# A change to a kernel

A Trainium2 kernel in raw Bass. Each change is traced through the code before it is run; then its result is given, and at the end why.

## The inputs

From the reference program:

~~~python
D_MODEL = 1024
BATCH = 1
SEQ = 256
DEPTH = 2
CONV_CH = D_MODEL // 2
CONV_WIDTH = 31
SB_HEADS = 8
SB_HEAD_DIM = 64
SB_WIDTH = SB_HEADS * SB_HEAD_DIM
Q_BLOCK = 128
EV_IN = 2 * CONV_CH + 3 * SB_WIDTH
EV_OUT_IN = CONV_CH + SB_WIDTH
LRU_WIDTH = D_MODEL
LRU_BLOCKS = 8
LRU_BLOCK_SIZE = LRU_WIDTH // LRU_BLOCKS
LRU_CONV_WIDTH = 4
LRU_C = 8.0
N_GROUPS = 4
EXPERTS_PER_GROUP = 4
N_EXPERTS = N_GROUPS * EXPERTS_PER_GROUP
TOP_K = 2
GROUP_SCORE_K = 2
D_FF_EXPERT = 512
MOE_BLOCK = 128
N_EVEN = (DEPTH + 1) // 2
N_ODD = DEPTH // 2
EPS = 1e-6
GRID_W = 64
CTX_LEN = 256
HEAD_DIM = 64
BLOCK = 128
WINDOW = 128
A_HEADS = 4
A_KV_HEADS = 2
B_HEADS = 4
B_KV_HEADS = 2
C_HEADS = 8
C_Q_RANK = 256
C_KV_RANK = 128
C_NOPE_DIM = 64
C_ROPE_DIM = 32
C_V_DIM = 64
D_MIX = (A_HEADS + B_HEADS) * HEAD_DIM + C_HEADS * C_V_DIM
D_FF = 4 * D_MODEL
ROPE_THETA = 10000.0
NORM_EPS = 1e-6
NEG_INF = -1e30
DEEPNORM_ALPHA = (2 * DEPTH) ** 0.25
DEEPNORM_BETA = (8 * DEPTH) ** -0.25
def setup_inputs(seed=0):
    out = dict(first_inputs(seed))
    for name, value in second_inputs(seed + 1).items():
        if name != "x":
            out[name + "_2"] = value
    return out
def setup_inputs(seed=0):
    import zlib
    import numpy as np
    out = dict(_drawn_inputs(seed))
    spreads = {}
    factors = {'ev_dw_b': 3.266,
     'ev_ln_g': 3.429,
     'ev_ln_b': 5.492,
     'ev_q_g': 2.865,
     'ev_k_g': 4.342,
     'od_conv_b': 2.675,
     'od_rg_b': 8.0,
     'od_ig_b': 4.665,
     'ctx_2': 6.501,
     'c_ctx_2': 2.748,
     'b_mod_2': 7.107,
     'sink_a_2': 64.0,
     'q_norm_b_2': 8.0,
     'k_norm_b_2': 8.0,
     'mla_q_norm_2': 8.0,
     'mla_kv_norm_2': 8.0,
     'w_uq_2': 5.377,
     'w_uk_2': 5.838}
    for name, (base, spread) in spreads.items():
        noise = np.random.default_rng([zlib.crc32(name.encode()), seed]).standard_normal(out[name].shape)
        drawn = base * np.exp(spread * noise) if base else spread * noise
        out[name] = __import__('jax').numpy.asarray(drawn.astype(out[name].dtype))
    for name, factor in factors.items():
        out[name] = (out[name] * factor).astype(out[name].dtype)
    return out
~~~

## The kernel

This version passes the check below. Parts that the changes do not touch are left out, as marked.

~~~python
import math
from contextlib import ExitStack
import numpy as np
import concourse.bass as bass
from concourse import mybir
P = 128
CW = 2048
NSLOT = 8
NCHUNK = 24 * 4 + 14 + 13 + 2 * 96 + 2 * 44
CAP = 128
EPS = 1e-6
ALPHA = 4.0 ** 0.25
PARAMS = [
    ("c", 8), ("c2", 8), ("cc2", 8), ("mod_b0", 48), ("mod_b1", 48), ("b_mod0", 48), ("b_mod1", 48),
    ("mixg0", 8), ("mixg1", 8), ("ffng0", 8), ("ffng1", 8), ("dww", 124), ("dwb", 4), ("lng", 4), ("lnb", 4),
    ("evq", 1), ("evk", 1), ("odw", 32), ("odb", 8), ("rgb", 8), ("igb", 8), ("lam", 8),
    ("qn0", 1), ("qn1", 1), ("kn0", 1), ("kn1", 1), ("mq0", 2), ("mq1", 2), ("mkv0", 1), ("mkv1", 1),
    ("l1g0", 8), ("l1g1", 8), ("l1b0", 8), ("l1b1", 8), ("l2g0", 8), ("l2g1", 8), ("l2b0", 8), ("l2b1", 8),
    ("rb", 16), ("sink0", 4), ("sink1", 4), ("rw", 128),
]
POFF = {}
_o = 0
# ... lines 23 to 25 left out
NPAR = _o
CONSTS = [("ident", 128), ("ones", 128), ("blk64", 128), ("ntri", 128), ("nones", 128), ("strict", 128),
          ("iota", 256), ("win0", 128), ("win1", 128), ("rot64", 128), ("rot32", 128), ("lt", 16),
          ("cos64", 256), ("sin64", 256), ("cos32", 256), ("sin32", 256)]
COFF = {}
# ... lines 31 to 34 left out
NCON = _o
def constants():
    c = np.zeros((P, NCON), np.float32)
    def put(name, a):
        o, w = COFF[name]
        c[:a.shape[0], o:o + a.shape[1]] = a
# ... lines 41 to 66 left out
    def angles(dim):
        n = dim // 4
        inv = np.power(np.float32(10000.0), -np.arange(n, dtype=np.float32) / np.float32(n)).astype(np.float32)
        t = np.arange(256)
        row, col = (t // 64).astype(np.float32), (t % 64).astype(np.float32)
        return np.concatenate([row[:, None] * inv, col[:, None] * inv], axis=1)
# ... lines 73 to 81 left out
    def __init__(self, sem, val):
        self.sem, self.val = sem, val
class Queue:
    def __init__(self, sem):
        self.sem, self.n, self.q, self.last, self.pending = sem, 0, [], None, []
    def __call__(self, fn, *after, sig=True):
        self.q.append((self.pending + list(after), fn, sig))
        self.pending = []
        if sig:
            self.n += 1
            self.last = Tok(self.sem, self.n)
            return self.last
    def emit(self, eng):
        self.regs = None
        self.run(eng, self.q, {})
    def run(self, eng, items, seen):
        def wait(after):
            for t in after:
                if t is None:
                    continue
                if isinstance(t, (list, tuple)):
                    wait(t)
                elif seen.get(t.sem.name, 0) < t.val:
                    eng.wait_ge(t.sem, t.val)
                    seen[t.sem.name] = t.val
# ... lines 107 to 124 left out
    def __init__(self, ap, after):
        self.ap, self.after = ap, after
class Above:
    def __init__(self, limit, items, n):
        self.limit, self.items, self.n = limit, items, n
class Slot:
    def __init__(self, t):
        self.t, self.free = t, []
class Turn:
    def __init__(self, slots):
        self.slots, self.i = slots, -1
    def take(self):
        self.i = (self.i + 1) % len(self.slots)
        return self.slots[self.i]
def build(nc, d):
    F32 = mybir.dt.float32
    ALU = mybir.AluOpType
    ACT = mybir.ActivationFunctionType
    AX = mybir.AxisListType
    MUL, ADD, MAX, MIN, SUB = ALU.mult, ALU.add, ALU.max, ALU.min, ALU.subtract
    plan = []
    with ExitStack() as ctx:
        R = mybir.dt.float32r
        WORK = 24576
        big = [("HH", 8 * 512), ("work", WORK)] + [(f"ring{i}", CW) for i in range(NSLOT)]
        def sb(name, n):
            return ctx.enter_context(nc.sbuf_tensor(name, [P, n], F32))
        with ExitStack() as first:
            HHt, work, *ring = [first.enter_context(nc.sbuf_tensor(n, [P, w], F32)) for n, w in big]
        halves = {n: ctx.enter_context(nc.sbuf_tensor(n + "_halves", [P, w], R)) for n, w in big}
        XXt = sb("XX", 8 * 512)
        par = sb("par", NPAR)
        con = sb("con", NCON)
        modt = [sb(f"modt{i}", 96) for i in range(2)]
        cnt = ctx.enter_context(nc.sbuf_tensor("cnt", [P, 16], mybir.dt.int32))
        m1t = sb("m1t", 32)
        condt = sb("condt", 24)
        small = sb("small", 256)
        bank = [ctx.enter_context(nc.psum_tensor(f"bank{i}", [P, 512], F32)) for i in range(8)]
        slot_sem = [ctx.enter_context(nc.semaphore(f"s_slot{i}")) for i in range(NSLOT)]
        s_ctx = ctx.enter_context(nc.semaphore("s_ctx"))
        s_in = ctx.enter_context(nc.semaphore("s_in"))
        s_out = ctx.enter_context(nc.semaphore("s_out"))
        s_more = [ctx.enter_context(nc.semaphore(f"s_more{i}")) for i in range(4)]
        T = Queue(ctx.enter_context(nc.semaphore("s_pe")))
        V = Queue(ctx.enter_context(nc.semaphore("s_dve")))
        A = Queue(ctx.enter_context(nc.semaphore("s_act")))
        G = Queue(ctx.enter_context(nc.semaphore("s_pool")))
        XX = XXt[:, :].rearrange("p (k n) -> p k n", k=8)
        HH = HHt[:, :].rearrange("p (k n) -> p k n", k=8)
        def par_(name, i=0, n=1, rows=slice(0, P)):
            o, w = POFF[name]
            return par[rows, o + i:o + i + n]
        def con_(name, rows=slice(0, P), a=0, b=None):
            o, w = COFF[name]
            return con[rows, o + a:o + (w if b is None else b)]
        def tt(E, out, a, b, op, *after):
            return E(lambda e: e.tensor_tensor(out, a, b, op), *after)
        def ts(E, out, a, s1, s2, op0, op1, *after):
            if s2 is None:
                return E(lambda e: e.tensor_scalar(out, a, s1, None, op0), *after)
            return E(lambda e: e.tensor_scalar(out, a, s1, s2, op0, op1), *after)
        def stt(out, a, s, b, op0, op1, *after):
            return V(lambda e: e.scalar_tensor_tensor(out=out, in0=a, scalar=s, in1=b, op0=op0, op1=op1), *after)
        def cp(E, out, a, *after):
            return E(lambda e: e.tensor_copy(out, a), *after)
        def act(out, a, f, *after, scale=1.0, bias=0.0, accum=None):
            if accum is None:
                return A(lambda e: e.activation(out, a, f, bias=bias, scale=scale), *after)
            return A(lambda e: e.activation(out, a, f, bias=bias, scale=scale, accum_out=accum), *after)
        def mm(out, l, r, start, stop, *after, sig=False, skip=False):
            return T(lambda e: e.matmul(out, l, r, start=start, stop=stop, skip_group_check=skip), *after, sig=sig)
        def mms(out, pairs, *after):
            for i, (l, r) in enumerate(pairs):
                t = mm(out, l, r, i == 0, i == len(pairs) - 1, *(after if i == 0 else ()), sig=i == len(pairs) - 1)
            return t
        def tp(out, a, *after, sig=False):
            n = a.shape[0]
            return T(lambda e: e.transpose(out, a, con_("ident", slice(0, n), 0, n)), *after, sig=sig)
        def vrecip(out, a, *after):
            return V(lambda e: e.reciprocal(out, a), *after)
        def join():
            qs = (T, V, A, G)
            ends = [q.last for q in qs]
            for q in qs:
                q.pending = [t for t in ends if t is not None]
        def bc(ap, n):
            return ap.unsqueeze(1).broadcast_to([ap.shape[0], n, ap.shape[1]])
        class Chunk:
            def __init__(self, i):
                self.slot, self.released = i % NSLOT, None
                self.ready = Tok(slot_sem[self.slot], 16 * (i // NSLOT + 1))
                self.t = ring[self.slot][:, :]
            def view(self, k):
                return self.t.rearrange("p (k n) -> p k n", k=k)
        def r_(ap):
            return halves[ap.tensor.name][:, ap.offset:ap.offset + ap.shape[1]]
        def split(hi, lo, src, E, *after):
            th = act(r_(hi), src, ACT.Copy, *after)
            return [th, tt(E, r_(lo), src, r_(hi).bitcast(F32), SUB, th)]
        class Halves:
            def __init__(self, hi, lo, c):
                self.hi, self.lo, self.free = hi, lo, []
                if c is not None:
                    self.h, self.l = self.cut(c)
            def cut(self, c):
                return [r_(a).rearrange("p (k c) -> p k c", c=c) for a in (self.hi, self.lo)]
        def mm3(out, l, r, start, stop, *after, sig=False):
            mm(out, l[0], r[0], start, False, *after)
            mm(out, l[0], r[1], False, False)
            return mm(out, l[1], r[0], False, stop, sig=sig)
        class Stream:
            def __init__(self, keys, bufs, c, pool=False):
                self.keys, self.bufs, self.c, self.pool = list(keys), Turn([Slot(b) for b in bufs]), c, pool
                self.q, self.n = [], 0
                for _ in range(len(bufs) - 1):
                    self.feed()
            def feed(self):
                if not self.keys:
                    return
                ck, s = chunk(*self.keys.pop(0)), self.bufs.take()
                h = Halves(s.t, ck.t, self.c)
                self.n += 1
                h.t = split(s.t, ck.t, ck.t, G if self.pool and self.n % 3 == 0 else V, ck.ready, s.free)
                h.ck, h.s = ck, s
                self.q.append(h)
            def take(self):
                return self.q.pop(0)
            def done(self, h, t):
                h.ck.released, h.s.free = t, [t]
                self.feed()
        chunks = []
        def chunk(*key):
            plan.append(key)
            chunks.append(Chunk(len(chunks)))
            return chunks[-1]
        def above(limit, body):
            qs = (T, V, A)
            held = [(q.q, q.n) for q in qs]
            assert not any(q.pending for q in qs)
            for q in qs:
                q.q = []
            body()
            for q, (items, n) in zip(qs, held):
                items.append(Above(limit, q.q, q.n - n))
                q.last = Tok(q.sem, q.n)
                q.q = items
        banks = Turn([Slot(b) for b in bank])
        class Modulation:
            def __init__(self, which, l, conds, parts, bias, out, acc, banks):
                n = len(conds)
                self.acc, self.banks = [Slot(a) for a in acc], banks
                self.mod = modt[out][:, 0:48 * n].rearrange("p (j n) -> p j n", n=n)
                self.ends = []
                self.gen = self.parts(which, l, conds, parts, bias)
            def step(self, n=1):
                for _ in range(n):
                    next(self.gen, None)
            def end(self):
                for _ in self.gen:
                    pass
                return self.mod, self.ends
            def parts(self, which, l, conds, parts, bias):
                acc = self.acc
                for g in range(3):
# ... lines 290 to 292 left out
                    for k in range(8):
# ... lines 294 to 296 left out
                        for i in on:
# ... lines 298 to 301 left out
                            else:
                                t = stt(a.t, w, c, a.t, MUL, ADD, ck.ready, a.end)
                            a.end = t
                        ck.released = t
                        yield
                    yield
                    b = self.banks.take()
                    free = list(b.free)
                    for i in on:
                        for j in range(16):
                            t = mm(b.t[:, 16 * i + j:16 * i + j + 1], acc[i].t[:, j // 2, P * (j % 2):P * (j % 2) + P],
                                   con_("ones", b=1), True, True, acc[i].end, free, t_in, sig=j == 15)
                        acc[i].free = [t]
                        free = [tt(V, self.mod[:, 16 * g:16 * g + 16, i], b.t[:, 16 * i:16 * i + 16],
                                   par_(bias, 16 * g, 16), ADD, t)]
                        self.ends += free
                    b.free = free
                    yield
        loads = [(par[:, :], d["par"]), (con[:, :], d["con"]), (XX[:, :, 0:256], d["xT"])]
        t_in, t_ctx = Tok(s_in, 16 * len(loads)), Tok(s_ctx, 16)
        o = POFF["c"][0]
        t_c = act(condt[:, :], par[:, o:o + 24], ACT.Silu, t_in)
        cond1 = [condt[:, 0:8]]
        cond2 = [condt[:, 8:16], condt[:, 16:24]]
        sqw = work[:, 0:2048].rearrange("p (k n) -> p k n", k=8)
        rst = work[:, 2048:2304]
        std = work[:, 2304:2560]
        MW = 2560
        def rms_mod(x, gname, mod, s0, t_mod, t_x):
            ta = stt(m1t[:, 0:8], mod[:, s0 + 8:s0 + 16, 0], 1.0, par_(gname, 0, 8), ADD, MUL, t_mod)
            tq = tt(V, sqw, x, x, MUL, t_x)
            b = bank[0]
            t = mms(b[:, 0:256], [(con_("ones"), sqw[:, k, :]) for k in range(8)], tq)
            t = act(std, b[:, 0:256], ACT.Sqrt, t, scale=1.0 / 1024, bias=EPS)
            t = vrecip(rst, std, t)
            t = tt(V, sqw, x, bc(rst, 8), MUL, t)
            ends = []
            for k in range(8):
                ends.append(ts(V, HH[:, k, 0:256], sqw[:, k, :], m1t[:, k:k + 1], mod[:, s0 + k, 0:1], MUL, ADD, t, ta))
            return ends
        X1 = XX[:, :, 0:256]
        H1 = HH[:, :, 0:256]
        O1 = HH[:, :, 256:512]
        def moe(l, mod, t_h, which, ml, conds, parts, bias, out):
            w = [MW]
            def wk(n):
                w[0] += n
                return work[:, w[0] - n:w[0]]
            bR = bank[0]
            rw = par_("rw", 0, 128).rearrange("p (k e) -> p k e", k=8)
            for t2 in range(2):
                t = mms(bR[:, 16 * t2:16 * t2 + 16], [(H1[:, k, P * t2:P * t2 + P], rw[:, k, :]) for k in range(8)], t_h)
            sc, bi, top, sel, gate, mask, pq = [wk(32) for _ in range(7)]
            c1, c2 = wk(128), wk(128)
            gs, gsel, den, rden = wk(8), wk(8), wk(2), wk(2)
            g4 = lambda ap: ap.rearrange("p (g e) -> p g e", e=4)
            ge = lambda ap: ap.rearrange("p (g e f) -> p g e f", e=4, f=4)
            lt = con_("lt").rearrange("p (e f) -> p e f", e=4)
            def rank_below(out, v, n, lim, t):
                a = v.unsqueeze(2).broadcast_to([P, n, 4, 4])
                b = v.unsqueeze(3).broadcast_to([P, n, 4, 4])
                x1, x2 = ge(c1[:, 0:16 * n]), ge(c2[:, 0:16 * n])
                ta = tt(V, x1, a, b, ALU.is_gt, t)
                tb = tt(V, x2, a, b, ALU.is_equal, t)
                tb = tt(V, x2, x2, lt.unsqueeze(1).broadcast_to([P, n, 4, 4]), MUL, tb)
                tb = tt(V, x1, x1, x2, ADD, ta, tb)
                tb = V(lambda e: e.tensor_reduce(out, x1, AX.X, ADD), tb)
                return ts(V, out, out, float(lim), None, ALU.is_lt, None, tb)
            t_s = act(sc, bR[:, 0:32], ACT.Sigmoid, t)
            t_b = tt(V, bi.rearrange("p (a e) -> p a e", a=2), sc.rearrange("p (a e) -> p a e", a=2), bc(par_("rb", 0, 16), 2), ADD, t_s)
            t_t = rank_below(g4(top), g4(bi), 8, 2, t_b)
            t = tt(V, sel, bi, top, MUL, t_t)
# ... lines 374 to 381 left out
            t_gate = t
            bP = bank[1]
            mm(bP[:, 0:16], con_("strict"), mask[:, 0:16], True, True, t_m)
            mms(bP[:, 16:32], [(con_("strict"), mask[:, 16:32]), (con_("ones"), mask[:, 0:16])])
            t = mms(bP[:, 32:48], [(con_("ones"), mask[:, 0:16]), (con_("ones"), mask[:, 16:32])])
            t_pq = stt(pq, bP[:, 0:32], 1.0, mask, ADD, MUL, t)
            t_n = V(lambda e: e.tensor_reduce(den[0:1, 0:1], bP[0:1, 32:48], AX.X, MAX), t, t_d)
            t_n = cp(V, cnt[0:1, 0:4], den[0:1, 0:1].broadcast_to([1, 4]), t_n)
# ... lines 390 to 392 left out
            Y = [bank[4 + i // 2][:, 256 * (i % 2):256 * (i % 2) + 256] for i in range(8)]
            bs = Turn([Slot(bank[i]) for i in range(4)])
            for s in bs.slots:
                s.free = [t_s, t_pq, t_n]
            t_rows = []
            for a in range(2):
                for h in range(2):
                    b = bs.take()
                    for k in range(4):
                        t = tp(b.t[:, P * k:P * k + P], H1[:, 4 * h + k, P * a:P * a + P], b.free, t_h, sig=k == 3)
                    o_ = rows[:, a, 512 * h:512 * h + 512]
                    t_rows.append(act(o_, b.t[:, :], ACT.Copy, t) if h else cp(V, o_, b.t[:, :], t))
                    b.free = [t_rows[-1]]
            t_z = [V(lambda e, i=i: e.memset(bank[4 + i][:, :], 0.0)) for i in range(4)]
            k8 = lambda ap: ap.rearrange("p (k c) -> p k c", c=CAP)
            Pm, Pg = [[Slot(k8(wk(2 * CAP))) for _ in range(2)] for _ in range(2)]
            PT = [Slot(wk(256)) for _ in range(2)]
# ... lines 410 to 414 left out
            def pick(e, r, p, g):
                io = con_("iota", a=CAP * r, b=CAP * r + CAP)
                for a in range(2):
                    i = 16 * a + e
                    tg = ts(V, g.t[:, a, :], io, pq[:, i:i + 1], gate[:, i:i + 1], ALU.is_equal, MUL, t_pq, t_gate, g.free)
                for a in range(2):
                    i = 16 * a + e
                    t = ts(V, p.t[:, a, :], io, pq[:, i:i + 1], None, ALU.is_equal, None, p.free)
                return t, tg
            def spread(g, dst, tg):
                b = bs.take()
                for a in range(2):
                    t = tp(b.t[:, P * a:P * a + P], g.t[:, a, :], b.free, tg, sig=a == 1)
                g.free = [t]
                te = act(dst.t, b.t[:, 0:256], ACT.Copy, t, dst.free)
                b.free = [te]
                return te
# ... lines 432 to 444 left out
            def swiglu(b1, b3, t1, t3):
                te = act(sl.t, b1.t[:, :], ACT.Silu, t1, sl.free)
                b1.free = [te]
                te = tt(V, ag.t, sl.t, b3.t[:, :], MUL, te, t3, ag.free)
                sl.free = b3.free = [te]
                return te
            def turn(dst, ta, whole=False):
                b = bs.take()
                for f in range(4):
                    t = tp(b.t[:, P * f:P * f + P], ag.t[:, P * f:P * f + P], ta, b.free, sig=f == 3)
                ag.free = [t]
                b.free = [cp(V, dst.hi, b.t[:, :], t, dst.free)] if whole else split(dst.hi, dst.lo, b.t[:, :], V, t, dst.free)
                return b.free
            def scatter(y, ty, pt, t_pt, last):
                for o_ in range(8):
                    t = mm(Y[o_], y.t[:, P * o_:P * o_ + P], pt.t, False, last, ty, t_pt, t_z, sig=o_ == 7, skip=True)
                y.free = pt.free = [t]
                return t
            def yrow(y, j, b, t):
                o_ = y.t[:, 512 * j:512 * j + 512]
                b.free = [act(o_, b.t[:, :], ACT.Copy, t, y.free) if j else cp(V, o_, b.t[:, :], t, y.free)]
                return b.free
# ... lines 467 to 482 left out
            def down(e):
                ends = []
                for j in range(2):
                    b, h = bs.take(), st.take()
                    for f in range(4):
                        t = mm3(b.t[:, :], (aT.h[:, f, :], aT.l[:, f, :]), (h.h[:, f, :], h.l[:, f, :]), f == 0, f == 3,
                                h.t, b.free, tok["aT"], sig=f == 3)
                    ends.append(yrow(yg[e % 2], j, b, t))
                    st.done(h, t)
                aT.free = [t]
                tok["y", e] = ends
            def ahead(e):
                t, tg = tok["P", e]
                tok["xg", e] = gather(Pm[e % 2], xg[e % 2], t)
                tok["PT", e] = spread(Pg[e % 2], PT[e % 2], tg)
            def beyond(t):
# ... lines 499 to 503 left out
                def load():
                    i = len(loads)
                    if i < len(keys):
                        s, sem, at = bufs[i % 2], s_more[2 * l + i % 2], plan.index(keys[i][1])
                        A(lambda e: e.dma_start(s.t, d["ws"][at]).then_inc(sem, 16), s.free, sig=False)
                        loads.append((s, Tok(sem, 16 * (i // 2 + 1))))
# ... lines 510 to 514 left out
                for e in range(16):
# ... lines 516 to 540 left out
                    a.free = [t]
                    scatter(y, ty, pt, t_pt, e == 15)
            bg = Modulation(which, ml, conds, parts, bias, out, [HH[:, :, 256:512], XX[:, :, 256:512]], bs)
            keys = [(n, l, e, j) for e in range(16) for n, j in (("w1", 0), ("w3", 0), ("w1", 1), ("w3", 1), ("w2", 0), ("w2", 1))]
            st = Stream(keys, [work[:, WORK - CW * (i + 1):WORK - CW * i] for i in range(5)], 512, True)
            tok["P", 0] = pick(0, 0, Pm[0], Pg[0])
            ahead(0)
            for e in range(16):
                bg.step()
                if e < 15:
                    tok["P", e + 1] = pick(e + 1, 0, Pm[(e + 1) % 2], Pg[(e + 1) % 2])
                up(e)
                if e > 0:
                    scatter(yg[(e - 1) % 2], tok["y", e - 1], PT[(e - 1) % 2], tok["PT", e - 1], False)
                tok["aT"] = turn(aT, tok["a"])
                bg.step()
                if e < 15:
                    ahead(e + 1)
                down(e)
            nxt = bg.end()
            done = scatter(yg[1], tok["y", 15], PT[1], tok["PT", 15], True)
            above(CAP, lambda: beyond(done))
            t_y = T.last
            ends = []
            for o_ in range(8):
                ends.append(stt(X1[:, o_, :], Y[o_], mod[:, 40 + o_, 0:1], X1[:, o_, :], MUL, ADD, t_y))
            return ends, nxt
        def even(mod, t_h):
            w = [MW]
            def wk(n):
                w[0] += n
                return work[:, w[0] - n:w[0]]
            up = wk(4 * 286).rearrange("p (c n) -> p c n", c=4)
            cv = wk(1024).rearrange("p (c n) -> p c n", c=4)
            qT = wk(1024).rearrange("p (c n) -> p c n", c=4)
            kT = wk(1024).rearrange("p (c n) -> p c n", c=4)
            vt = wk(1024).rearrange("p (c n) -> p c n", c=2)
            sg = wk(1024).rearrange("p (c n) -> p c n", c=4)
            t0 = V(lambda e: e.memset(up[:, :, 0:30], 0.0))
            bs = Turn([Slot(b) for b in bank[0:7]])
            val = []
            t_u = []
            for j in range(2):
                ck = chunk("evin", j)
                b = bs.take()
                for m in range(2):
                    t = mms(b.t[:, 256 * m:256 * m + 256], [(ck.view(8)[:, k, P * m:P * m + P], H1[:, k, :]) for k in range(8)],
                            ck.ready, b.free, t_h)
                ck.released = t
                val.append((b, t))
            for j in range(2):
                ck = chunk("evin", 2 + j)
                b = bs.take()
                for m in range(2):
                    t = mms(b.t[:, 256 * m:256 * m + 256], [(ck.view(8)[:, k, P * m:P * m + P], H1[:, k, :]) for k in range(8)],
                            ck.ready, b.free)
                ck.released = t
                ta = act(sg[:, 2 * j:2 * j + 2, :], b.t[:, :].rearrange("p (m n) -> p m n", m=2), ACT.Sigmoid, t)
                b.free = [ta]
                vb, tv = val[j]
                tu = tt(V, up[:, 2 * j:2 * j + 2, 30:286], sg[:, 2 * j:2 * j + 2, :],
                        vb.t[:, :].rearrange("p (m n) -> p m n", m=2), MUL, ta, tv)
                vb.free = [tu]
                t_u.append(tu)
            t_cv = [None] * 4
            gp = Turn([Slot(wk(256)) for _ in range(2)])
            def taps(c, a, z):
                for j in range(a, z):
                    xin = up[:, c, j:j + 256]
                    wj = par_("dww", 31 * c + j)
                    if c == 3 and j == 0:
                        t_cv[c] = ts(G, cv[:, c, :], xin, wj, par_("dwb", c), MUL, ADD, t_u[c // 2], t0)
                    elif c == 3:
                        g = gp.take()
                        t = ts(G, g.t, xin, wj, 0.0, MUL, ADD, g.free)
                        t_cv[c] = tt(G, cv[:, c, :], cv[:, c, :], g.t, ADD, t, t_cv[c])
                        g.free = [t_cv[c]]
                    elif j == 0:
                        t_cv[c] = ts(V, cv[:, c, :], xin, wj, par_("dwb", c), MUL, ADD, t_u[c // 2], t0)
                    else:
                        t_cv[c] = stt(cv[:, c, :], xin, wj, cv[:, c, :], MUL, ADD, t_cv[c])
            gq = small[:, 0:1]
            t_gq = ts(V, gq, par_("evq"), 0.125, None, MUL, None, t_in)
            t_qk = {}
            sq = [sqw[:, 0:2, :], sqw[:, 2:4, :]]
            rs = [sqw[:, 4:6, :], sqw[:, 6:8, :]]
            use = [[], []]
            for n, (dst, gain) in enumerate(((qT, gq), (kT, par_("evk")))):
                for j in range(2):
                    i = (2 * n + j) % 2
                    ck = chunk("evin", 4 + 2 * n + j)
                    b = bs.take()
                    for m in range(2):
                        t = mms(b.t[:, 256 * m:256 * m + 256],
                                [(ck.view(8)[:, k, P * m:P * m + P], H1[:, k, :]) for k in range(8)], ck.ready, b.free)
                    ck.released = t
                    pv = b.t[:, :].rearrange("p (m n) -> p m n", m=2)
                    ta = act(sq[i], pv, ACT.Square, t, use[i])
                    b2 = bs.take()
                    t2 = mms(b2.t[:, :], [(con_("blk64"), sq[i].rearrange("p m n -> p (m n)"))], ta, b2.free)
                    ta = act(rs[i], b2.t[:, :].rearrange("p (m n) -> p m n", m=2), ACT.Sqrt, t2, use[i], scale=1.0 / 64, bias=EPS)
                    b2.free = [ta]
                    tv = vrecip(sq[i], rs[i], ta, t2)
                    tv = stt(dst[:, 2 * j:2 * j + 2, :], pv, gain, sq[i], MUL, MUL, tv, t_gq)
                    b.free = [tv]
                    use[i] = [tv]
                    t_qk[n, j] = tv
                    for c in range(4):
                        taps(c, 4 * (2 * n + j), 4 * (2 * n + j) + 4)
            t_v = []
            for j in range(2):
                ck = chunk("evin", 8 + j)
                b = bs.take()
                for t2 in range(2):
                    t = mms(b.t[:, 256 * t2:256 * t2 + 256],
                            [(H1[:, k, P * t2:P * t2 + P], ck.view(8)[:, k, :]) for k in range(8)], ck.ready, b.free)
                ck.released = t
                ta = act(vt[:, :, 256 * j:256 * j + 256], b.t[:, :].rearrange("p (m n) -> p m n", m=2), ACT.Copy, t)
                b.free = [ta]
                t_v.append(ta)
                for c in range(4):
                    taps(c, 16 + 4 * j, 20 + 4 * j)
            free = [f for s in bs.slots for f in s.free]
            zb = Turn([Slot(bank[i]) for i in range(3)])
            bb = Turn([Slot(bank[i]) for i in (3, 4)])
            ob = Turn([Slot(bank[i]) for i in (5, 6)])
            for s in zb.slots + bb.slots + ob.slots:
                s.free = free
            az = Turn([Slot(wk(384)) for _ in range(2)])
            sp = Turn([Slot(wk(384)) for _ in range(2)])
            wt = Turn([Slot(wk(384)) for _ in range(2)])
            st = con_("strict")
            two = lambda ap: ap.rearrange("p (a n) -> p a n", n=128)[:, 0:3:2, :]
            S_, B_ = {}, {}
            o_end = [None]
            pair = {}
            for i in range(10):
                if i < 8:
                    c, r = i // 2, slice(64 * (i % 2), 64 * (i % 2) + 64)
                    z = zb.take()
                    mm(z.t[:, 0:256], kT[r, c, 0:128], qT[r, c, :], True, True, z.free, t_qk[0, c // 2], t_qk[1, c // 2])
                    t = mm(z.t[:, 256:384], kT[r, c, 128:256], qT[r, c, 128:256], True, True, sig=True)
                    a, s = az.take(), sp.take()
                    ta = act(a.t, z.t[:, 0:384], ACT.Abs, t, a.free)
                    ta = act(a.t, a.t, ACT.Exp, ta, scale=-1.0)
                    ta = act(a.t, a.t, ACT.Ln, ta, bias=1.0)
                    tv = stt(s.t, z.t[:, 0:384], 0.0, a.t, MAX, ADD, ta, s.free)
                    a.free = z.free = [tv]
                    tv = tt(V, two(s.t), two(s.t), bc(st, 2), MUL, tv)
                    S_[i] = (s, tv)
                    for c in range(4):
                        taps(c, 24 + i, min(31, 25 + i))
                if 1 <= i <= 8:
                    h = i - 1
                    c, r = h // 2, slice(64 * (h % 2), 64 * (h % 2) + 64)
                    s, ts_ = S_[h]
                    b = bb.take()
                    mm(b.t[:, 0:256], kT[r, c, 0:128], qT[r, c, :], True, False, b.free, skip=True)
                    mm(b.t[:, 0:256], con_("ntri"), s.t[:, 0:256], False, False, ts_, skip=True)
                    mm(b.t[:, 128:256], con_("nones"), s.t[:, 256:384], False, False, skip=True)
                    mm(b.t[:, 256:384], kT[r, c, 128:256], qT[r, c, 128:256], False, False, skip=True)
                    t = mm(b.t[:, 256:384], con_("ntri"), s.t[:, 256:384], False, True, sig=True, skip=True)
                    s.free = [t]
                    x = wt.take()
                    tv = ts(V, x.t, b.t[:, 0:384], 0.0, None, MIN, None, t, x.free)
                    b.free = [tv]
                    ta = act(x.t, x.t, ACT.Exp, tv)
                    tv = tt(V, two(x.t), two(x.t), bc(st, 2), MUL, ta)
                    B_[h] = (x, tv)
                if i >= 2:
                    h = i - 2
                    c, r = h // 2, slice(64 * (h % 2), 64 * (h % 2) + 64)
                    x, tx = B_[h]
                    if h % 2 == 0:
                        pair[0] = ob.take()
                    o = pair[0]
                    mm(o.t[r, 0:256], vt[:, 0, 64 * h:64 * h + 64], x.t[:, 0:256], True, False, o.free, tx, t_v, skip=True)
                    t = mm(o.t[r, 128:256], vt[:, 1, 64 * h:64 * h + 64], x.t[:, 256:384], False, True, sig=True, skip=True)
                    x.free = [t]
                    if h % 2 == 1:
                        ta = act(O1[:, 4 + c, :], o.t[:, 0:256], ACT.Copy, t)
                        o.free = [ta]
                        o_end[0] = ta
            b = bank[4]
            sq4 = sqw[:, 0:4, :]
            mu, rstd = rst, std
            t_all = list(t_cv)
            t = mms(b[:, 0:256], [(con_("ones"), cv[:, k, :]) for k in range(4)], t_all, bb.slots[1].free)
            t = ts(V, mu, b[:, 0:256], 1.0 / 512, None, MUL, None, t)
# ... lines 730 to 734 left out
            t2 = tt(V, cv, cv, bc(mu, 4), MUL, t2)
            t_o = []
            for c in range(4):
                t_o.append(act(O1[:, c, :], cv[:, c, :], ACT.Silu, t2, scale=par_("lng", c), bias=par_("lnb", c)))
            return t_o + [o_end[0]]
        def project_out(name, src, mod, t_src):
            ends = []
            bs = Turn([Slot(b) for b in bank[0:7]])
            for j in range(4):
                ck = chunk(name, j)
                b = bs.take()
                for m in range(2):
                    t = mms(b.t[:, 256 * m:256 * m + 256], [(ck.view(8)[:, k, P * m:P * m + P], src[:, k, :]) for k in range(8)],
                            ck.ready, b.free, t_src)
                ck.released = t
                for m in range(2):
                    o_ = 2 * j + m
                    tv = stt(X1[:, o_, :], b.t[:, 256 * m:256 * m + 256], mod[:, 16 + o_, 0:1], X1[:, o_, :], MUL, ADD, t)
                    ends.append(tv)
                b.free = [tv]
            return ends
        def odd(mod, t_h):
            w = [MW]
            def wk(n):
                w[0] += n
                return work[:, w[0] - n:w[0]]
# ... lines 761 to 766 left out
            sm = lambda i: small[:, 8 * i:8 * i + 8]
            lam = par_("lam", 0, 8)
            t = act(sm(2), lam, ACT.Abs, t_in)
            t = act(sm(3), sm(2), ACT.Exp, t, scale=-1.0)
            t = ts(V, sm(4), sm(3), 2.0, None, ADD, None, t)
# ... lines 772 to 783 left out
            t0 = V(lambda e: e.memset(xp[:, :, 0:3], 0.0))
            bs = Turn([Slot(b) for b in bank[0:7]])
            t_x, t_y = {}, []
            def half(j):
                ck = chunk("odin", j)
                b = bs.take()
                for m in range(2):
                    t = mms(b.t[:, 256 * m:256 * m + 256], [(ck.view(8)[:, k, P * m:P * m + P], H1[:, k, :]) for k in range(8)],
                            ck.ready, b.free, t_h)
                ck.released = t
                pv = b.t[:, :].rearrange("p (m n) -> p m n", m=2)
# ... lines 795 to 798 left out
                else:
                    ta = act(xp[:, c:c + 2, 3:259], pv, ACT.Copy, t)
                    for m in range(2):
                        n = c + m
                        tv = ts(V, xc[:, n, :], xp[:, n, 0:256], par_("odw", 4 * n), par_("odb", n), MUL, ADD, ta, t0)
                        for q in range(1, 4):
                            tv = stt(xc[:, n, :], xp[:, n, q:q + 256], par_("odw", 4 * n + q), xc[:, n, :], MUL, ADD, tv)
                        t_x[n] = tv
                b.free = [ta]
            for j in range(4, 8):
# ... lines 809 to 812 left out
            for n in range(8):
                b = bs.take()
                mms(b.t[:, 0:256], [(vw[:, n, :], xc[:, n, :])], ck.ready, b.free, t_x[n])
                t = mms(b.t[:, 256:512], [(vw[:, 8 + n, :], xc[:, n, :])])
                t_r.append(act(rr[:, n, :], b.t[:, 0:256], ACT.Sigmoid, t, bias=par_("rgb", n)))
                t_i.append(act(ii[:, n, :], b.t[:, 256:512], ACT.Sigmoid, t, bias=par_("igb", n)))
                b.free = [t_i[-1]]
            ck.released = t
            for j in range(4):
                half(j)
            t_ix = tt(V, ii, ii, xc, MUL, t_i, [t_x[n] for n in range(8)])
            t_a = []
            for n in range(8):
# ... lines 826 to 828 left out
            f = lambda ap: ap.rearrange("p c n -> p (c n)")
            t = stt(f(th), f(sqw), 1.0, f(th), ADD, MUL, t)
            t = act(th, th, ACT.Sqrt, t, scale=-1.0)
            t = tt(V, ii, ii, th, MUL, t, t_ix)
# ... lines 833 to 837 left out
        def mix2(l, mod, t_mod, t_x):
            last = l == 1
            w = [0]
            def wk(n):
                w[0] += n
                return work[:, w[0] - n:w[0]]
            def wt_(k, n):
                return wk(k * n).rearrange("p (k n) -> p k n", k=k)
            NQ = 256 if last else 512
# ... lines 847 to 852 left out
            sq, t1, t2_ = wk(1024), wk(512), wk(512)
            s1 = m1t[:, 0:16].rearrange("p (k n) -> p k n", n=2)
            t = ts(V, s1, mod[:, 8:16, :], 1.0, None, ADD, None, t_mod)
            t_h = []
            for k in range(8):
                for n in range(2):
                    c = slice(256 * n, 256 * n + 256)
                    t_h.append(ts(V, HH[:, k, c], XX[:, k, c], s1[:, k, n:n + 1], mod[:, k, n:n + 1], MUL, ADD, t, t_x))
            bs = Turn([Slot(b) for b in bank])
            def proj(ck, cols, n, off=0, rows=None):
                b = bs.take()
                wv = ck.view(8)
                dst = (b.t[:, 0:n] if rows is None else b.t[rows, 0:n])
                return b, mms(dst, [(wv[:, k, cols], HH[:, k, 0:n]) for k in range(8)], ck.ready, b.free, t_h)
            def rope64(q, t_q, out_free=None):
                b = bs.take()
                t = mms(b.t[:, 0:256], [(con_("rot64"), q[:, 0:256])], t_q, b.free)
                ta = tt(V, t1[:, 0:256], q[:, 0:256], con_("cos64"), MUL, t_q, scr[0])
                tb = tt(V, t2_[:, 0:256], b.t[:, 0:256], con_("sin64"), MUL, t, scr[0])
                b.free = [tb]
                tc = tt(V, q[:, 0:256], t1[:, 0:256], t2_[:, 0:256], ADD, ta, tb, t)
                scr[0] = [tc]
                return tc
            scr = [[]]
            def head_norm(b, t, dst, gain, n, t_gain=None):
                ta = act(sq[:, 0:n], b.t[:, 0:n], ACT.Square, t, scr[0])
                b2 = bs.take()
                tm = mms(b2.t[:, 0:n], [(con_("blk64"), sq[:, 0:n])], ta, b2.free)
                ta = act(sq[:, 512:512 + n], b2.t[:, 0:n], ACT.Sqrt, tm, scale=1.0 / 64, bias=EPS)
                b2.free = [ta]
                tv = vrecip(sq[:, 0:n], sq[:, 512:512 + n], ta)
                tv = stt(dst[:, 0:n], b.t[:, 0:n], gain, sq[:, 0:n], MUL, MUL, tv, t_gain)
                b.free = [tv]
                scr[0] = [tv]
                return tv
            def values(ck, cols, dst):
                b = bs.take()
                wv = ck.view(8)
                for i in range(4):
                    t = mms(b.t[:, P * i:P * i + P], [(HH[:, k, P * i:P * i + P], wv[:, k, cols]) for k in range(8)],
                            ck.ready, b.free, t_h)
                ta = act(dst, b.t[:, :].rearrange("p (i n) -> p i n", i=4), ACT.Copy, t)
                b.free = [ta]
                return t, ta
            def qcols(i):
                return lambda wv, k: wv[:, k, P * i:P * i + P]
# ... lines 899 to 957 left out
            R = slice(64, 96)
# ... lines 959 to 1008 left out
            O = HH
# ... lines 1010 to 1027 left out
            N = len(units)
            SM, PT = {}, {}
            cur = [None]
            t_o = []
            for i in range(N + 3):
                if i < N:
# ... lines 1034 to 1052 left out
                    if h < 4:
# ... lines 1054 to 1062 left out
                        else:
                            td = [cp(V, s.t[:, 0:n], b.t[:, 0:n], t, fr)]
                        te = cp(V, s.t[:, n:n + 1], par_(f"sink{l}", h), fr)
                        b.free = td
                        t = V(lambda e, s=s, n=n, nm=nm: e.tensor_reduce(nm, s.t[:, 0:n + 1], AX.X, MAX, negate=True), td, te, s4.free)
# ... lines 1068 to 1090 left out
                if i >= 3:
# ... lines 1092 to 1110 left out
                    if r == 1:
                        tc = cp(V, O[:, c, 128 * q:128 * q + 128], o.t[:, 0:128], tl)
                        o.free = [tc]
                        t_o.append(tc)
            return t_o
        def ln_res(n, sc, gname, bname, l, t_x):
            tmp = work[:, 0:4096].rearrange("p (k n) -> p k n", k=8)
            mu = work[:, 4096:4608]
            rs = work[:, 4608:5120]
            x = XX[:, :, 0:n]
            b, b2 = bank[0], bank[1]
            t = mms(b[:, 0:n], [(con_("ones"), XX[:, k, 0:n]) for k in range(8)], t_x)
            t = ts(V, mu[:, 0:n], b[:, 0:n], 1.0 / 1024, None, MUL, None, t)
            tq = []
            tm = []
            for k in range(8):
                tm.append(tt(V, XX[:, k, 0:n], XX[:, k, 0:n], mu[:, 0:n], SUB, t))
                tq.append(act(tmp[:, k, 0:n], XX[:, k, 0:n], ACT.Square, tm[-1]))
            for k in range(8):
                t = mm(b2[:, 0:n], con_("ones"), tmp[:, k, 0:n], k == 0, k == 7, tq[k], sig=k == 7)
# ... lines 1131 to 1133 left out
            for k in range(8):
                tv = tt(V, XX[:, k, 0:n], XX[:, k, 0:n], rs[:, 0:n], MUL, t)
                ends.append(act(XX[:, k, 0:n], XX[:, k, 0:n], ACT.Identity, tv, scale=par_(f"{gname}{l}", k), bias=par_(f"{bname}{l}", k)))
            return ends
        def gated(dst, src, mod, j, n, ends, t, tmp_slot):
            s = tmp_slot.take()
            ta = []
            for q in range(n // 256):
                c = slice(256 * q, 256 * q + 256)
                ta.append(act(s.t[:, c], src[:, c], ACT.Copy, t, s.free, scale=mod[:, j, q:q + 1]))
            tv = stt(dst[:, 0:n], dst[:, 0:n], ALPHA, s.t[:, 0:n], MUL, ADD, ta)
            s.free = [tv]
            ends.append(tv)
            return ta
        def layer2(l, t_x, mod, t_mod, bg):
            last = l == 1
            n = 256 if last else 512
            t_o = mix2(l, mod, t_mod, t_x)
            join()
            bs = Turn([Slot(b) for b in bank])
            tmp = Turn([Slot(work[:, 512 * i:512 * i + 512]) for i in range(2)])
            ends = []
            for j in range(4):
                ck = chunk("wout", l, j)
                for m in range(2):
                    b = bs.take()
                    t = mms(b.t[:, 0:n], [(ck.view(8)[:, k, P * m:P * m + P], HH[:, k, 0:n]) for k in range(8)], ck.ready, b.free, t_o)
                    b.free = gated(XX[:, 2 * j + m, :], b.t, mod, 16 + 2 * j + m, n, ends, t, tmp)
                ck.released = t
            order = [("fc1", 0)]
# ... lines 1164 to 1168 left out
            join()
            t_x = ln_res(n, None, "l1g", "l1b", l, ends)
            s1 = m1t[:, 16:32].rearrange("p (k n) -> p k n", n=2)
            t = ts(V, s1[:, :, 0:n // 256], mod[:, 32:40, 0:n // 256], 1.0, None, ADD, None)
            off = [0]
            def area(m):
                off[0] += m
                return work[:, off[0] - m:off[0]]
            Hh = area(4096)
            Fs = [Halves(area(2048), area(2048), 512) for _ in range(2)]
            rl = Turn([Slot(area(512)) for _ in range(2)])
            assert off[0] <= WORK - 5 * CW
            X = Halves(Hh, HHt[:, :], 512)
            t_h = []
            t0 = A.last
            for k in range(8):
                th = []
                for q in range(n // 256):
                    c = slice(256 * q, 256 * q + 256)
                    th.append(ts(V, HH[:, k, c], XX[:, k, c], s1[:, k, q:q + 1], mod[:, 24 + k, q:q + 1], MUL, ADD, t, t_x[k]))
                c = slice(512 * k, 512 * k + n)
                t_h.append(split(Hh[:, c], HHt[:, c], HHt[:, c], V, th, t_x))
            t_a = [act(XX[:, k, 0:n], XX[:, k, 0:n], ACT.Copy, t_h[k], scale=ALPHA) for k in range(8)]
            join()
            bs = Turn([Slot(b) for b in bank[0:7]])
            def fc1(f):
                F = Fs[f % 2]
                F.t = []
                for j in range(2):
                    w_ = st.take()
                    wh, wl = w_.cut(256)
                    for m in range(2):
                        b, c = bs.take(), slice(P * m, P * m + P)
                        for k in range(8):
                            t = mm3(b.t[:, 0:n], (wh[:, k, c], wl[:, k, c]), (X.h[:, k, 0:n], X.l[:, k, 0:n]), k == 0, k == 7,
                                    w_.t, b.free, t_h[k], sig=k == 7)
                        s = rl.take()
                        ta = act(s.t[:, 0:n], b.t[:, 0:n], ACT.Relu, t, s.free)
# ... lines 1207 to 1211 left out
                    st.done(w_, t)
                    bg.step()
            t_xo = {}
            def fc2(f):
                F = Fs[f % 2]
                for j in range(2):
                    w_ = st.take()
                    wh, wl = w_.cut(512)
                    for m in range(4):
                        o_, b, c = 4 * j + m, bs.take(), slice(P * m, P * m + P)
                        for k in range(4):
                            t = mm3(b.t[:, 0:n], (wh[:, k, c], wl[:, k, c]), (F.h[:, k, 0:n], F.l[:, k, 0:n]), k == 0, k == 3,
                                    w_.t, b.free, F.t[k], sig=k == 3)
                        te = []
                        for q in range(n // 256):
                            c = slice(256 * q, 256 * q + 256)
                            te.append(stt(XX[:, o_, c], b.t[:, c], mod[:, 40 + o_, q:q + 1], XX[:, o_, c], MUL, ADD, t, t_a[o_], t_xo.get(o_)))
                        t_xo[o_] = b.free = te
                    st.done(w_, t)
                    bg.step()
                F.free = [t]
            for name, f in order:
                (fc1 if name == "fc1" else fc2)(f)
            ends = list(t_xo.values())
            join()
            t_x = ln_res(n, None, "l2g", "l2b", l, ends)
            join()
            return t_x
        wacc = [work[:, WORK - 10240 + 2048 * i:WORK - 8192 + 2048 * i].rearrange("p (k n) -> p k n", k=8) for i in range(2)]
        mod, t_mod = Modulation("mod", 0, cond1, [3], "mod_b0", 0, wacc, Turn([Slot(bank[7])])).end()
        t_h = rms_mod(X1, "mixg0", mod, 0, t_mod, t_in)
        join()
        t_o = even(mod, t_h)
        join()
        t_x = project_out("evout", O1, mod, t_o)
        t_h = rms_mod(X1, "ffng0", mod, 24, t_mod, t_x)
        join()
        t_x, (mod, t_mod) = moe(0, mod, t_h, "mod", 1, cond1, [3], "mod_b1", 1)
        join()
        t_h = rms_mod(X1, "mixg1", mod, 0, t_mod, t_x)
        join()
        t_o = odd(mod, t_h)
        join()
        t_x = project_out("odout", O1, mod, t_o)
        t_h = rms_mod(X1, "ffng1", mod, 24, t_mod, t_x)
        join()
        t_x, (mod, t_mod) = moe(1, mod, t_h, "mod2", 0, cond2, [3, 3], "b_mod0", 0)
        ctx_after, ctx_at = T.last, len(chunks)
        join()
        bg = Modulation("mod2", 1, cond2, [3, 1], "b_mod1", 1, wacc, Turn([Slot(bank[7])]))
        t_x = layer2(0, [t_x, t_ctx], mod, t_mod, bg)
        mod, t_mod = bg.end()
        t_x = layer2(1, t_x, mod, t_mod, bg)
        assert len(plan) == NCHUNK
        block = ctx.enter_context(nc.Block())
        @block.sync
        def _(sp):
            for dst, src in loads:
                sp.dma_start(dst, src).then_inc(s_in, 16)
            for i, ck in enumerate(chunks):
                if i == ctx_at:
                    sp.wait_ge(ctx_after.sem, ctx_after.val)
                    sp.dma_start(XX[:, :, 256:512], d["cT"]).then_inc(s_ctx, 16)
                if i >= NSLOT:
                    r = chunks[i - NSLOT].released
                    sp.wait_ge(r.sem, r.val)
                sp.dma_start(ck.t, d["ws"][i]).then_inc(slot_sem[ck.slot], 16)
            for t in t_x:
                sp.wait_ge(t.sem, t.val)
            sp.dma_start(d["out"], XX[:, :, 0:256]).then_inc(s_out, 16)
            sp.wait_ge(s_out, 16)
        @block.tensor
        def _(pe):
            T.emit(pe)
        @block.vector
        def _(dve):
            V.emit(dve)
        @block.scalar
        def _(a):
            A.emit(a)
        @block.gpsimd
        def _(pool):
            G.emit(pool)
    return plan
def lay_out(x, plan):
    f = lambda a: np.asarray(a)
    def cols(a):
        a = f(a).reshape(-1, P)
        return a.T
    def tiles(w, c0, c1):
        w = w[:, c0:c1]
        return w.reshape(-1, P, w.shape[1]).transpose(1, 0, 2)
    X = {k: f(v) for k, v in x.items()}
# ... lines 1305 to 1350 left out
    def put(name, a):
        o, w = POFF[name]
        par[:, o:o + w] = a
# ... lines 1354 to 1387 left out
def kernel(**inputs):
# ... lines 1389 to 1394 left out
    d = {n: nc.dram_tensor(f"in_{n}_dram", s, f32, kind="ExternalInput").ap() for n, s in shapes.items()}
    d["out"] = nc.dram_tensor("out_0_dram", (P, 8, 256), f32, kind="ExternalOutput").ap()
# ... lines 1397 to 1402 left out
~~~

## The check

Each version is built for the chip and then run in the instruction-level simulator with its race detector on. The run must end, and the outputs must be finite and agree with the reference within bounds. A version can fail by a data race, a semaphore race, a deadlock, NaN or inf, wrong values, a read of memory that it has not written, or a refusal by the build. The simulator fills memory that was never written with NaN and refuses most reads of bytes that still belong to an earlier tile. The race detector takes semaphore waits and drains, with what follows from them, as order. Queue order serves between TensorE's matmuls and transposes, except in the row-tile case below; on another engine it does not order a compute instruction's write after an earlier compute instruction's read, whatever the distance. It also counts as data races, when nothing orders them, two engines on one PSUM bank and 32-partition quadrant, reads included; two matmuls from different row tiles of one tiling mode into one bank and quadrant; and two Pool instructions in which different Q7 cores both read or both write the same 16 partitions, the cores being counted from each operand's start partition. A wait on an engine's compute instruction covers its earlier compute instructions. Most reads of SBUF or PSUM bytes last written under another tensor's name are refused, padding included.

## Change 1, to the kernel above

~~~diff
--- before.py
+++ after.py
@@ -327,14 +327,17 @@
         rst = work[:, 2048:2304]
         std = work[:, 2304:2560]
         MW = 2560
-        def rms_mod(x, gname, mod, s0, t_mod, t_x):
-            ta = stt(m1t[:, 0:8], mod[:, s0 + 8:s0 + 16, 0], 1.0, par_(gname, 0, 8), ADD, MUL, t_mod)
+        def rms_mod(x, gname, mod, s0, t_mod, t_x, bg=None):
             tq = tt(V, sqw, x, x, MUL, t_x)
             b = bank[0]
             t = mms(b[:, 0:256], [(con_("ones"), sqw[:, k, :]) for k in range(8)], tq)
             t = act(std, b[:, 0:256], ACT.Sqrt, t, scale=1.0 / 1024, bias=EPS)
             t = vrecip(rst, std, t)
             t = tt(V, sqw, x, bc(rst, 8), MUL, t)
+            if bg is not None:
+                bg.step(11)
+                t_mod = list(bg.ends)
+            ta = stt(m1t[:, 0:8], mod[:, s0 + 8:s0 + 16, 0], 1.0, par_(gname, 0, 8), ADD, MUL, t_mod)
             ends = []
             for k in range(8):
                 ends.append(ts(V, HH[:, k, 0:256], sqw[:, k, :], m1t[:, k:k + 1], mod[:, s0 + k, 0:1], MUL, ADD, t, ta))
@@ -565,7 +568,7 @@
             for o_ in range(8):
                 ends.append(stt(X1[:, o_, :], Y[o_], mod[:, 40 + o_, 0:1], X1[:, o_, :], MUL, ADD, t_y))
             return ends, nxt
-        def even(mod, t_h):
+        def even(t_h, bg):
             w = [MW]
             def wk(n):
                 w[0] += n
@@ -588,6 +591,7 @@
                             ck.ready, b.free, t_h)
                 ck.released = t
                 val.append((b, t))
+                bg.step(2)
             for j in range(2):
                 ck = chunk("evin", 2 + j)
                 b = bs.take()
@@ -602,6 +606,7 @@
                         vb.t[:, :].rearrange("p (m n) -> p m n", m=2), MUL, ta, tv)
                 vb.free = [tu]
                 t_u.append(tu)
+                bg.step(2)
             t_cv = [None] * 4
             gp = Turn([Slot(wk(256)) for _ in range(2)])
             def taps(c, a, z):
@@ -645,6 +650,7 @@
                     b.free = [tv]
                     use[i] = [tv]
                     t_qk[n, j] = tv
+                    bg.step()
                     for c in range(4):
                         taps(c, 4 * (2 * n + j), 4 * (2 * n + j) + 4)
             t_v = []
@@ -658,6 +664,7 @@
                 ta = act(vt[:, :, 256 * j:256 * j + 256], b.t[:, :].rearrange("p (m n) -> p m n", m=2), ACT.Copy, t)
                 b.free = [ta]
                 t_v.append(ta)
+                bg.step()
                 for c in range(4):
                     taps(c, 16 + 4 * j, 20 + 4 * j)
             free = [f for s in bs.slots for f in s.free]
@@ -688,6 +695,7 @@
                     a.free = z.free = [tv]
                     tv = tt(V, two(s.t), two(s.t), bc(st, 2), MUL, tv)
                     S_[i] = (s, tv)
+                    bg.step()
                     for c in range(4):
                         taps(c, 24 + i, min(31, 25 + i))
                 if 1 <= i <= 8:
@@ -1238,10 +1246,12 @@
             join()
             return t_x
         wacc = [work[:, WORK - 10240 + 2048 * i:WORK - 8192 + 2048 * i].rearrange("p (k n) -> p k n", k=8) for i in range(2)]
-        mod, t_mod = Modulation("mod", 0, cond1, [3], "mod_b0", 0, wacc, Turn([Slot(bank[7])])).end()
-        t_h = rms_mod(X1, "mixg0", mod, 0, t_mod, t_in)
+        bg = Modulation("mod", 0, cond1, [3], "mod_b0", 0, [XX[:, :, 256:512]], Turn([Slot(bank[7])]))
+        mod = bg.mod
+        t_h = rms_mod(X1, "mixg0", mod, 0, None, t_in, bg)
         join()
-        t_o = even(mod, t_h)
+        t_o = even(t_h, bg)
+        t_mod = bg.end()[1]
         join()
         t_x = project_out("evout", O1, mod, t_o)
         t_h = rms_mod(X1, "ffng0", mod, 24, t_mod, t_x)
~~~

### Trace

**Step 1. Hunks.**
- `rms_mod`: `ta` (writes `m1t[:, 0:8]`) moves behind the normalisation. With `bg`, 11 steps run first and `t_mod` becomes `list(bg.ends)`.
- `even(t_h, bg)`: `mod` is dropped. Steps are added: 2 in each of the two value trips, 2 in each of the two gate trips, 1 in each of four q/k trips, 1 in each of two v trips, and 1 in each of eight head trips.
- Top level: the first Modulation is no longer drained at once. Its accumulator changes from `wacc` (in `work`) to `XX[:, :, 256:512]`. Its bank stays 7. `bg.end()` comes after `even`, before `join()`.

**Step 2. Does `step(11)` produce what `rms_mod` reads?**
One g gives 8 yields in the k loop, one plain yield, and one after the matmuls and the `tt`. Steps 1 to 8 take chunks k=0..7, step 9 reaches the plain yield, and step 10 issues the 16 matmuls and writes `self.mod[:, 0:16, 0]`, appending to `ends`. Step 11 takes g=1, k=0. The reads are `mod[:, 8:16, 0]` and `mod[:, k, 0:1]` for k=0..7, all inside 0:16. `list(bg.ends)` is evaluated after the steps, so it holds that one token. `ta` waits on it, and the `ts` calls wait on `ta`. Parts of the generator are left out; the printed yields give this count.

**Step 3. Do later steps write the columns that `rms_mod` reads?**
g=1 writes 16:32 and g=2 writes 32:48 of `modt[0]`. They are disjoint from 0:16. Closed.

**Step 4. Total steps.**
30 resumes reach the last yield. The counts run 11, 15, 19, 23, 25, then 26 to 33 in the head loop. Step 20 (first q/k trip) does g=1's matmuls, and step 30 (head i=4) does g=2's. Later steps use `next(self.gen, None)`, which is harmless after exhaustion. `end()` then returns `(mod, ends)`, and `[1]` is the token list.

**Step 5. Who else reads `mod` 16 and up?**
`project_out` reads `mod[:, 16 + o_, 0:1]` without any `t_mod`. Is it ordered? `bg.end()` precedes `join()`, and `join` puts `V.last` into V's pending. The first V call afterwards is `project_out`'s `stt`, which waits on it. A V token covers every earlier V instruction, the three `tt` writes included. The second `rms_mod` also has the full `t_mod`.

**Step 6. The moved `ta` and the `m1t` WAR.**
On V, queue order does not order a write after an earlier read. In the first call nothing read `m1t` before. For `ffng0`, the first call's `ts` reads lie before the join that precedes `even`, and another join follows it. For `mixg1`, the join after `moe` leaves its pending tokens on the first V call, now `tq` instead of `ta`. That wait sits in V's queue ahead of `ta`, so `ta` is covered. For `ffng1`, the joins around `odd` do the same. No wait disappears.

**Step 7. First use of `par` and `con` in the reordered opening.**
`tq` waits `t_in`, which covers all three loads (16·3 = 48 on `s_in`). The ones matmul waits `tq`, so `con` is ordered transitively. `ta` reads `par` behind `tq` in V. The modulation matmuls carry `t_in` themselves.

**Step 8. Accumulator in `XX[:, :, 256:512]`.**
Is this memory in use? The initial DMA writes `XX[:, :, 0:256]` only. `X1` is that half, and `O1` lies in `HH`. The printed lines of `even` touch `work`, `HH`, `small` and the ring, not this half. The context DMA writes it at `ctx_at`, after `sp.wait_ge(ctx_after...)`, long after the join. `moe` writes the half again as its second accumulator when two conditions are given, behind joins. The view is [128, 8, 256] with row stride 512, a plain three-dimensional SBUF pattern; the matmul operand `acc[i].t[:, j // 2, ...]` is 128 contiguous columns. Only `acc[0]` is needed, because `conds` has one entry and the matmul indexes `acc[i]`.

The k=0 write is in left-out lines. It must overwrite rather than accumulate, as the old region in `work` was likewise never filled, so the new address adds no unwritten read. Its order against the previous g's matmuls is carried by `acc[i].free = [t]` as set in the printed part; the generator's own waits are unaltered by the interleaving, since tokens are explicit.

**Step 9. PSUM bank 7.**
`even` turns over `bank[0:7]`, then banks 0..2, 3..4 and 5..6, then `bank[4]`; `rms_mod` uses bank 0. Bank 7 is touched by modulation matmuls and their V reader: matmul token to `tt`, then `b.free` to the next group's matmuls. Lines in `even`'s tail are left out, but g=2 finished issuing at i=4, and its V read at step 30 precedes the tail's V work. Whether the tail touches bank 7 is unseen.
Does a modulation group disturb open groups? A start flag clears bits within its own bank and quadrants only, as the Trainium skill's PSUM page states. The pairs left open in banks 5/6 are untouched. Row-tiled matmuls in the head loop write other banks.

**Step 10. Ring deadlock.**
Indices 0..8 are modulation chunks. Then come evin0 at 9, modulation 10 and 11, evin1 at 12, modulation 13 and 14, evin2 at 15, and so on. Sync issues load 8 after chunk 0's release and load 12 after chunk 4's. At step 19, g=1's plain yield takes no chunk. Every modulation trip in the k loop sets its own `ck.released` before its yield, and every evin chunk is released before the next `chunk` call. So chunk i−8's release was issued before chunk i existed, and it depends only on earlier-issued tokens. Each queue follows that same issue order, so no cycle exists. At the q/k trips the V step may stall for its chunk; that load needs only earlier releases.

**Step 11. Plan and data.**
There are still 24 modulation chunks, so `len(plan) == NCHUNK` holds. `Chunk` gets index and semaphore value from creation order, and the weights are laid out from `plan`; `lay_out`'s body is partly left out, though its `plan` argument carries the new order.

**Step 12. Added neighbours on V.**
Between `tv` and `taps`, the modulation `stt` touches only ring, `condt` and `XX`. `taps` chains by `t_cv`, and scratch `sq`/`rs` by `use[i]`. Pool's `cv[:, 3, :]` does not meet these operands. V's and T's pending lists after the join go to `even`'s memset and first matmul, before the first step.

**Step 13. Weighing.**
No fault was found. The riskiest new access is `rms_mod` reading `mod` 0:16 while the generator is unfinished, closed by the 10-step count and `t_mod = list(bg.ends)`. Next is `project_out`'s unguarded read, closed by `bg.end()` before `join()`. The left-out generator and tail lines carry the remaining risk. The forecast is a pass.

Verdict before the run: it passes the check (chance of passing: 93 in 100).

### Result

The version passed the check.

## Why change 1 passed

A near version deadlocked:

~~~text
DeadlockException: Deadlock detected!
simulate(): machine quiescent with 5 timeline(s) still parked — deadlock:
  Core 0: DVE waits for an instruction of its own.
  The program has branches, so an instruction said to be still to come may never run.
  Core 0: DVE is stuck at I-12760 (EventSemaphore, just before kernel.py:188): s_dve (Sem116) is 12 and must be >= 64. DVE I-12761 (TensorScalarPtr, kernel.py:188) would add 1, but comes 1 instruction after this wait, on the same engine; 2269 more instructions would add to it.
[cut]
~~~

From that version to this one:

~~~diff
--- before.py
+++ after.py
@@ -337,5 +337,5 @@
             if bg is not None:
                 bg.step(11)
-                t_mod = bg.ends
+                t_mod = list(bg.ends)
             ta = stt(m1t[:, 0:8], mod[:, s0 + 8:s0 + 16, 0], 1.0, par_(gname, 0, 8), ADD, MUL, t_mod)
             ends = []
~~~

Deferred waits decide this, by the code's own rule. `Queue.__call__` stores `self.pending + list(after)`, a shallow copy, and `wait` walks nested lists only at emit, after the whole kernel is recorded. `Modulation` grows its list in place with `self.ends += free`. Passing `bg.ends` itself would therefore give `ta` all three groups' tokens. `t_mod = list(bg.ends)` copies the list while it holds only group 0's token.

The near version's message fits. DVE waits before a scalar-tensor-tensor for `s_dve` >= 64 with the value at 12, likely at `ta`, whose own increment comes after the wait.

Both numbers recount if each group takes eleven resumes, one yield likely lying in the left-out lines, and all eight chunk operations run on V. Three V operations, eight accumulations and one `tt` give 12. Going on through `ta`, the eight `ts`, and `even` up to the third q/k trip, group 1's `tt` is increment 64. That `tt` stands behind `ta` on the same in-order engine, so the wait can never end.

The later `project_out` read is kept right by `bg.end()` before `join()`, whose V token covers all three groups.

On a chip. No chip run of this version is shown, and a pass in the simulator leaves that open.

The trace in hindsight. The forecast was right. Step 2's "it holds that one token" decides it, but the trace never says that a live list would be read at emit.

By the message's 12 and 64, these are false:
- Step 2, "step 9 reaches the plain yield": step 10 does, if the unseen yield stands before the k loop. "step 10 issues the 16 matmuls": step 11 does. "Step 11 takes g=1, k=0": step 12 takes that chunk, and step 13 issues its V operation.
- Step 4, "30 resumes": 33. "Step 20 (first q/k trip)": group 1's matmuls come at step 22, third trip; group 2's at step 33, head i=7.
- Step 9, "finished issuing at i=4" and "its V read at step 30": i=7 and step 33, still before the tail.
- Step 10, "Indices 0..8 are modulation chunks": 0..7. "evin0 at 9": 8, with modulation at 9 and 10, evin1 at 11, modulation at 12 and 13, and evin2 at 14; the plain yield is step 21, not "step 19".
- Step 13, "closed by the 10-step count": group 0 takes 11 steps, exactly what `bg.step(11)` gives, with none to spare.

Step 2 rested on left-out generator lines. The pass settles the doubts over bank 7 and the generator's accumulator waits in the simulator only.

To carry over. When a change passes a growing token list to a queue that resolves its waits only at emit, check whether the list is copied at that point. Later in-place additions can make an instruction wait for ones behind it on its own engine.
